# A change to a kernel

A Trainium2 kernel in raw Bass. Each change is traced through the code before it is run; then its result is given, and at the end why.

## The inputs

From the reference program:

~~~python
D_MODEL = 2048
BATCH = 1
SEQ = 256
DEPTH = 1
DEC_BATCH = 1
DEC_SEQ = 64
PAST_LEN = 256
CHUNK = 64
Q_BLOCK = 128
ATT_HEADS = 8
ATT_HD = 64
ATT_WIDTH = ATT_HEADS * 2 * ATT_HD
ROPE_DIM = ATT_HD // 4
ROPE_THETA = 500000.0
SSM_WIDTH = D_MODEL - ATT_WIDTH
SSM_P = 16
SSM_GROUPS = SSM_WIDTH // SSM_P
SSM_N = 64
DT_MIN = 0.001
DT_MAX = 0.1
IN_WIDTH = 3 * ATT_WIDTH + SSM_WIDTH
PEER_HEADS = 8
PEER_KEYS = 128
PEER_EXPERTS = PEER_KEYS * PEER_KEYS
PEER_QDIM = 256
PEER_HALF = PEER_QDIM // 2
PEER_TOPK = 16
PEER_BLOCK = 128
EPS = 1e-6
NEG_INF = -1e30
kernel_name = 'hymba_diffattn_s5_peer_stream_step'
~~~

The reference program's inputs, by name, type and shape:

~~~text
x_prompt: float32 [1, 256, 2048]
x_sample: float32 [1, 64, 2048]
cache_k: float32 [1, 1, 256, 8, 2, 64]
cache_v: float32 [1, 1, 256, 8, 128]
state_ssm_re: float32 [1, 1, 64, 64]
state_ssm_im: float32 [1, 1, 64, 64]
norm1_g: float32 [1, 2048]
w_in: float32 [1, 2048, 4096]
q_norm_g: float32 [1, 64]
k_norm_g: float32 [1, 64]
lambda_q1: float32 [1, 64]
lambda_k1: float32 [1, 64]
lambda_q2: float32 [1, 64]
lambda_k2: float32 [1, 64]
subln_g: float32 [1, 128]
ssm_a_re: float32 [1, 64, 64]
ssm_a_im: float32 [1, 64, 64]
ssm_log_dt: float32 [1, 64]
ssm_b_re: float32 [1, 64, 64, 16]
ssm_b_im: float32 [1, 64, 64, 16]
ssm_c_re: float32 [1, 64, 16, 64]
ssm_c_im: float32 [1, 64, 16, 64]
ssm_d: float32 [1, 1024]
w_glu: float32 [1, 1024, 1024]
b_glu: float32 [1, 1024]
w_out: float32 [1, 2048, 2048]
norm2_g: float32 [1, 2048]
w_peer_q: float32 [1, 2048, 2048]
peer_keys: float32 [1, 8, 2, 128, 128]
peer_u: float32 [1, 16384, 2048]
peer_v: float32 [1, 16384, 2048]
~~~

## The kernel

This version passes the check below. Parts that the changes do not touch are left out, as marked.

~~~python
import math
import numpy as np
import concourse.bass as bass
from concourse import mybir
from contextlib import ExitStack
F32 = mybir.dt.float32
F32R = mybir.dt.float32r
BF16 = mybir.dt.bfloat16
U32 = mybir.dt.uint32
I32 = mybir.dt.int32
ALU = mybir.AluOpType
ACT = mybir.ActivationFunctionType
AX = mybir.AxisListType
P = 128
D = 2048
T_PROMPT, T_SAMPLE = 256, 64
T = T_PROMPT + T_SAMPLE
TILES = [(0, 128), (128, 128), (256, 64)]
NT = len(TILES)
DC = D // P
COLS = 512
BLOCK = 2048
HEADS, HD = 8, 64
# ... lines 24 to 27 left out
CH_PROMPT, CH_SAMPLE = T_PROMPT // STEP, T_SAMPLE // STEP
# ... lines 29 to 31 left out
PH, PK, TOPK = 8, 128, 16
HC = 2 * PH
EPS = 1e-6
LAM_INIT = 0.8 - 0.6 * math.exp(-0.3 * 0)
SLOTS = 4
# ... lines 37 to 40 left out
GCH = PK // GI
GT = 16
TP = T_PROMPT
GTB = TP // GT
PICKS = PH * TOPK
# ... lines 46 to 55 left out
KEYS_OF = [128, 256, 320]
# ... lines 57 to 59 left out
def gate_batches(block):
    blocks, total = GATE_LAST - GATE_FIRST + 1, TP // 4
# ... lines 62 to 71 left out
def build(nc, io):
    ctx = ExitStack()
    def sb(name, shape, dt=F32):
        return ctx.enter_context(nc.sbuf_tensor(name, shape, dt))
    def sem(name):
        return ctx.enter_context(nc.semaphore(name))
    with ctx:
        ring = sb("ring", [P, SLOTS, BLOCK])
        ident = sb("ident", [P, P])
        iota = sb("iota", [P, PK])[:, :]
# ... lines 82 to 86 left out
        h_parts = sb("h_parts", [P, 2, 2, TP], F32R)
        psum = ctx.enter_context(nc.psum_tensor("psum", [P, 8, COLS], F32))
# ... lines 89 to 95 left out
        def at(word, *dims):
            n = math.prod(dims)
            assert word + n <= 29392, (word, dims)
            r = experts[:, word:word + n]
            if len(dims) == 2:
                return r.rearrange("p (a b) -> p a b", a=dims[0])
            if len(dims) == 3:
                return r.rearrange("p (a b c) -> p a b c", a=dims[0], b=dims[1])
            return r
        def spread(ap, *shape):
            return ap.broadcast_to(list(shape))
# ... lines 107 to 119 left out
        os_, ov, orr = stat(HEADS), stat(HEADS), stat(HEADS)
# ... lines 121 to 159 left out
        qkT = at(3072, 16, T)
        ckT, cv = at(8192, HEADS, PAST), at(10240, 2, 1024)
        sm = [at(12288 + 640 * i, 2, T) for i in range(3)]
        wT = at(18432, 2, 3, 128)
        o_tok = [at(w, 1024) for w in (19200, 20480, 21504)]
        sq_o = at(1536, 1024)
        zb = [at(23248 + 320 * i, T) for i in range(3)]
        x2T = at(24272, DC, T)
        sq2 = at(0, 4, T)
        rb2 = at(1280, T)
        ones2 = at(1600, P)
        xn2T = at(5120, DC, T)
        x2_rows = at(10240, D)
        xs_rows = at(20480, D)
        qT = at(17408, HC, T)
        keys = at(22528, D)
        sc = at(10240, NT, D)
        sc2 = at(16384, 4, PK)
        cand, cand2 = at(18432, PH, 256), at(16384, PH, 256)
        eq_k = at(18432, PH * TOPK, TOPK)
        base = 24576
        sv, sif = at(base, NT * HC, TOPK), at(base + 768, NT * HC, TOPK)
        si = at(base + 1536, 4 * TOPK).bitcast(U32).rearrange("p (a b) -> p a b", a=4)
        fv = at(base + 1600, PH, TOPK)
        fp = at(base + 1728, 128).bitcast(U32).rearrange("p (a b) -> p a b", a=PH)
        pa_u, pb_u = at(base + 1856, 128).bitcast(U32), at(base + 1984, 128).bitcast(U32)
        pa, pb = at(base + 2112, PH, TOPK), at(base + 2240, PH, TOPK)
        gs = at(base + 2368, PH)
        gate, pick_i, pick_j = at(base + 2376, NT, 128), at(base + 2760, NT, 128), at(base + 3144, NT, 128)
        def ex(word, n, dt=F32):
            r = experts[:, word:word + n]
            return r if dt == F32 else r.bitcast(dt)
        H = ex(0, max(SECS) * TP).rearrange("p (i t) -> p i t", i=max(SECS))
        gstream = [ex(12288 + GI * TP * i, GI * TP) for i in range(2)]
        acc = ex(16384, DC * TP).rearrange("p (a b) -> p a b", a=DC)
        rows = [ex(20480 + D * i, D) for i in range(3)]
        xs = ex(26624, D)
        accs = ex(26624, D)
        g_stage = [ex(12288 + GT * PK * i, GT * PK) for i in range(2)]
        oneB = [ex(20480 + 1024 * i, 1024).rearrange("p (t j) -> p t j", t=8) for i in range(2)]
        oneA = [ex(22528 + 1024 * i, 1024).rearrange("p (t j) -> p t j", t=8) for i in range(2)]
        gT, iT, jT = (ex(28104 + TP * i, TP) for i in range(3))
# ... lines 202 to 209 left out
        def bank(b, n=COLS):
            return psum[:, b, 0:n]
        names = """consts g1 x0 x1 x2 x3 x_hi1 x_lo1 sq1 ones ss1 rb rbs rbt rtr rst s5in
# ... lines 213 to 215 left out
            qsq hvar hstd q_ok k_ok qk_tr qkT v_out k_out cache zeros
            s_mm s_mx s_exp w_ready w_tr wT pv o_out ovar ostd o_ok o_tr o_hi o_lo
            y_hi y_lo glu_s s_ok s_hi s_lo x_re x2_out sq2 ss2 rb2 std2 rn2 rt2 rst2 x2_tr x2_rows x2_sv xn2 x2_hi x2_lo u2_hi u2_lo
            keys qT sc_mm sc_out gmx gex picks pick_tr iota_ps eqa one gs_mm gs_out gw0 gw1 gm0 gm1
            h_g h_c h_f e_w h_hi h_lo e_o e_acc acc_in x_sv y_out xs_tr xs_rows
            xs_sv eid sid xs_in gr0 gr1 gr2 row_used gelu_s sa_in ys ys_out dve""".split()
        S = {n: sem(n) for n in names}
# ... lines 223 to 234 left out
        CONSTS = [(ident[:, :], io["ident"]), (g2, io["norm2_g"]),
                  (iota, io["iota"].partition_broadcast(P)), (rope, io["rope"]), (qk_g[:, 0, :], io["q_g"].partition_broadcast(P)),
# ... lines 237 to 240 left out
        S5IN = [(prm[:, 2, :], io["log_dt"]), (prm[:, 0, :], io["a_re"]), (prm[:, 1, :], io["a_im"])] + [
            (bcin[:, i, :], io[n]) for i, n in enumerate(("b_re", "b_im", "c_re", "c_im"))]
        ALL_CONSTS = 16 * len(CONSTS)
        def low_of(block):
            if block < B_PQ:
                return "f_lo", 0
            return ("w_lo", B_PQ) if block < B_DVE else ("v_lo", B_DVE)
        x_flat = x_parts[:, :, :, :].rearrange("p a d t -> p (a d t)")
        def both_of(dc):
            r, q = divmod(dc, 4)
            word = DC * T * (q // 2) + 4 * T * r + 2 * TP * (q % 2)
            return x_flat[:, word:word + 2 * TP]
        PQ_ORDER = [4 * r + q for r in PQ_ROWS for q in range(4)]
        xd = x_parts[:, :, :, :].rearrange("p a d t -> p (a d t)").rearrange("p (d c) -> p d c", d=DC)
        LOW_AT = (384, 512, 320)
        def unit_at(u):
            return ATT_AT + 7 * u // 4
        def exps(u):
            return 2 * u
        def score_banks(u):
            return psum[0:TILES[u // HEADS][1], 4:6, 0:T]
        def in_time(ap):
            return ap.rearrange("p (c j) -> p j c", j=STEP)
        def by_step(ap):
            return ap.rearrange("p (j c) -> p j c", j=STEP)
        def kernel_of(g):
            return Tm[:, (g // 16 + 3) % 4, :, g % 16]
        def states_of(ri, par):
            of = slice(64 * par, 64 * par + 64)
            return (HB[ri][of, :, CH * par:CH * par + CH].rearrange("p x (s c) -> p x s c", s=SEGS),
                    HP[of, :, 0:SEG, GP * ri:GP * ri + GP].rearrange("p s c x -> p x s c"))
        def ca_cols(ap):
            return ap.rearrange("p g (j n) -> p g j n", j=STEP)
        def ca_parts(x):
            four, g4 = (P, 4, STEP, SSM_P), slice(4 * x, 4 * x + 4)
            powers = [spread(w[:, :, g4].rearrange("p j g -> p g j").unsqueeze(3), *four) for w in (AJR, AJI)]
            outs = [spread(w.rearrange("p (g n) -> p g n", g=GP)[:, g4].unsqueeze(2), *four) for w in (bcin[:, 2, :], bcin[:, 3, :], nci)]
            return (*powers, *outs)
        @block.sync
        def _(sp):
# ... lines 281 to 290 left out
            for dst, src in CONSTS:
                sp.dma_start(dst, src).then_inc(S["consts"], 16)
# ... lines 293 to 303 left out
            for b in range(N_GLU):
                load("w_glu", b, B_GLU + b)
                if b == 1:
                    sp.wait_ge(S["q_ok"], NT)
                    sp.wait_ge(S["k_ok"], NT)
                    for n, (t0, r) in enumerate(TILES):
# ... lines 310 to 316 left out
            for c in range(2):
                sp.wait_ge(S["in_out"], NT * (4 + c + 1))
                sp.wait_ge(S["in_fold"], 4 + c + 1)
                for n, (t0, r) in enumerate(TILES):
# ... lines 321 to 333 left out
            def turn(source, first, base, i):
                for s in range(SLOTS):
                    src = io[source][bass.ds(i * SLOTS + (first + s), 1)].rearrange("o p n -> (o p) n")
                    name, since = low_of(base + s - SLOTS)
                    sp.wait_ge(S[name], i * (4 * SLOTS) + 4 * (base + s - SLOTS + 1 - since))
                    sp.dma_start(ring[:, s, :], src).then_inc(S[f"slot{s}"], 16)
# ... lines 340 to 365 left out
        def _(pool):
            for dst, src in S5IN:
                pool.dma_start(dst, src).then_inc(S["s5in"], 16)
# ... lines 369 to 419 left out
            pool.dma_start(acc, io["x_tmp"][:, :, 0:TP]).then_inc(S["acc_in"], 16)
# ... lines 421 to 423 left out
            pool.wait_ge(S["gs_mm"], TP // 4)
# ... lines 425 to 431 left out
        def _(act):
# ... lines 433 to 448 left out
            def project_out(c, n):
                (t0, r), m = TILES[n], NT * c + n
# ... lines 451 to 458 left out
                if n < 2:
                    act.activation(dst, bank(m % 4), ACT.Copy, scale=rstd[:, n:n + 1]).then_inc(S["in_out"], 1)
                else:
                    act.activation(dst, psum[64:128, m % 4, :], ACT.Copy, scale=rstd[64:128, 2:3]).then_inc(S["in_out"], 1)
            def state_weights_out(i):
# ... lines 464 to 466 left out
                act.activation(WTs[:, i % 2, :], bank(6 + i % 2), ACT.Copy).then_inc(S["wt"], 1)
            def squares(kind, n):
                r = TILES[n][1]
# ... lines 470 to 477 left out
            def head_std(m):
                r = TILES[m % NT][1]
                act.wait_ge(S["hvar"], m + 1)
                act.activation(hv[0:r, :], hv[0:r, :], ACT.Sqrt).then_inc(S["hstd"], 1)
            def y_out(f):
                k = min(6, GP - 6 * f)
                act.wait_ge(S["y_mm"], -(-(6 * f + k) // 4))
                act.activation(Yb[:, 12 * f:12 * f + 2 * k, :], bank(4 + f % 4, 2 * CH * k).rearrange("p (g c) -> p g c", g=2 * k),
# ... lines 486 to 495 left out
            def heads_T_out(m):
                n, kind, j = m // 4, m // 2 % 2, m % 2
                t0, r = TILES[n]
                act.wait_ge(S["qk_tr"], m + 1)
                act.activation(qkT[:, 8 * kind + 4 * j:8 * kind + 4 * j + 4, t0:t0 + r],
                               bank(4 + m % 4).rearrange("p (a b) -> p a b", a=4)[:, :, 0:r], ACT.Copy).then_inc(S["qkT"], 1)
            def exponentials(u):
                n = u // HEADS
                act.wait_ge(S["s_mx"], u + 1)
                if u == 0:
                    act.wait_ge(S["y_sv0"], 16 * STEP)
                    act.wait_ge(S["y_sv1"], 16 * STEP)
                r, kk = TILES[n][1], KEYS_OF[n]
                for c in range(2):
                    act.activation(sm[u % 3][0:r, c, 0:kk], score_banks(u)[:, c, 0:kk], ACT.Exp, bias=nb[0:r, u % 3, c:c + 1],
                                   scale=HD ** -0.5, accum_out=z[0:r, u % 3, c:c + 1]).then_inc(S["s_exp"], 1)
            def weights_T_out(u):
                n = u // HEADS
                r, kk = TILES[n][1], KEYS_OF[n]
                act.wait_ge(S["w_tr"], u + 1)
                if u >= 2:
                    act.wait_ge(S["pv"], u - 1)
                full = kk // P
                src = bank(6).rearrange("p (a b) -> p a b", a=4)
                act.activation(wT[:, u % 2, 0:full, 0:r], src[:, 0:full, 0:r], ACT.Copy).then_inc(S["wT"], 1)
                if kk % P:
                    act.activation(wT[0:64, u % 2, full, 0:r], src[0:64, full, 0:r], ACT.Copy).then_inc(S["wT"], 1)
            def values_out(u):
                n, h = divmod(u, HEADS)
                r = TILES[n][1]
                act.wait_ge(S["pv"], u + 1)
                act.activation(o_tok[n][0:r, 128 * h:128 * h + 128], psum[0:r, 7, 128 * (u % 2):128 * (u % 2) + 128], ACT.Copy,
                               scale=rz[0:r, u % 3, 0:1]).then_inc(S["o_out"], 1)
            def output_std(n):
                r = TILES[n][1]
                act.wait_ge(S["ovar"], n + 1)
                act.activation(ov[0:r, :], ov[0:r, :], ACT.Sqrt).then_inc(S["ostd"], 1)
            def o_high(m):
                n, j = divmod(m, 2)
                t0, r = TILES[n]
                act.wait_ge(S["o_tr"], m + 1)
                act.wait_ge(S["w_used"], 4 * B_OS)
                act.activation(x_parts[:, 0, 4 * j:4 * j + 4, t0:t0 + r], bank(4 + m % 4).rearrange("p (a b) -> p a b", a=4)[:, :, 0:r],
                               ACT.Copy).then_inc(S["o_hi"], 1)
            def gate_of_y(k):
# ... lines 541 to 543 left out
                act.activation(zb[k % 3], bank((k + 2) % 4, T), ACT.Sigmoid, bias=b_glu[:, k:k + 1]).then_inc(S["glu_s"], 1)
# ... lines 545 to 559 left out
            def x2_rows_out(c):
                act.wait_ge(S["x2_tr"], c + 1)
                act.activation(x2_rows[0:T_SAMPLE, 512 * c:512 * c + 512], psum[0:T_SAMPLE, 5 + c % 2, :], ACT.Copy).then_inc(S["x2_rows"], 1)
# ... lines 563 to 582 left out
            for p in range(16, 4 * B_PQ + 1):
# ... lines 584 to 620 left out
                for u in range(NT * HEADS):
# ... lines 622 to 652 left out
            act.dma_start(io["x2_tmp"], x2_rows[0:T_SAMPLE, :]).then_inc(S["x2_sv"], 16)
            for b in range(2, 5):
                high(B_PQ + b)
            def normed_high(i):
                act.wait_ge(S["w_used"], 4 * (B_PQ + 12 + i) + 4)
                for dc in PQ_ORDER[4 * i:4 * i + 4]:
                    act.wait_ge(S["xn2"], dc + 1)
                    act.activation(both_of(dc)[:, 0:TP], xn2T[:, dc, 0:TP], ACT.Copy).then_inc(S["x2_hi"], 1)
            def queries_out(c):
                act.wait_ge(S["w_used"], 4 * B_PQ + 16 * (c + 1))
                for k in range(4):
                    act.activation(qT[:, 4 * c + k, :], bank(4 * (c % 2) + k, T), ACT.Copy).then_inc(S["qT"], 1)
            def scores_out(c):
# ... lines 666 to 668 left out
                for n, (t0, r) in enumerate(TILES):
                    act.wait_ge(S["sc_mm"], NT * c + n + 1)
                    act.activation(sc[0:r, n, COLS * c:COLS * (c + 1)], psum[0:r, 4 * (c % 2) + n, :], ACT.Copy,
# ... lines 672 to 684 left out
            def gelu(s, k):
                if s == 0:
                    act.wait_ge(S["w_used"], 4 * (a_block(s) + k + 1))
                    act.activation(H[:, k, :], bank(k % 2, TP), ACT.Gelu_apprx_tanh).then_inc(S["h_g"], 1)
# ... lines 689 to 691 left out
            def low_half_out(s, k):
                act.wait_ge(S["w_used"], 4 * (a_block(s) + k + 1))
                act.activation(H[:, k, :], psum[:, k % 2, TP:COLS], ACT.Copy).then_inc(S["h_c"], 1)
# ... lines 695 to 700 left out
            def gates_out(m):
# ... lines 702 to 706 left out
                act.activation(stage, bank(2 + m % 3).rearrange("p (t i) -> p i t", t=4), ACT.Copy).then_inc(S["gs_out"], 1)
                if part == GT // 4 - 1:
                    act.wait_ge(S["gs_out"], m + 1)
# ... lines 710 to 716 left out
            for s in range(SECTIONS):
# ... lines 718 to 720 left out
                for b in range(n):
# ... lines 722 to 737 left out
                    if s == 0 and 1 <= b <= 4:
                        act.wait_ge(S["xs_tr"], b)
                        act.activation(xs_rows[0:T_SAMPLE, 512 * (b - 1):512 * b], psum[0:T_SAMPLE, 2 + b % 2, :], ACT.Copy).then_inc(S["xs_rows"], 1)
                    if s == 0 and b == 5:
                        act.wait_ge(S["xs_rows"], 4)
                        act.dma_start(io["xs_tmp"], xs_rows[0:T_SAMPLE, :]).then_inc(S["xs_sv"], 16)
                    if s == 0 and b in (GATE_EXP, SAMPLE_EXP):
                        for t in (0, 1) if b == GATE_EXP else (2,):
                            r = TILES[t][1]
                            act.wait_ge(S["gmx"], t + 1)
                            act.activation(gate[0:r, t, :], gate[0:r, t, :], ACT.Exp).then_inc(S["gex"], 1)
                    if s == 0:
# ... lines 750 to 754 left out
                        if b == SAMPLE_IDS:
                            act.wait_ge(S["eid"], 1)
                            act.wait_ge(S["picks"], NT)
                            for half in range(2):
                                to, of = slice(64 * half, 64 * half + 64), slice(PICKED * half, PICKED * (half + 1))
                                act.dma_start(ids[to, :], eid[0:T_SAMPLE, of]).then_inc(S["sid"], 16)
                                act.dma_start(gs_[to, :], gate[0:T_SAMPLE, 2, of]).then_inc(S["sid"], 16)
                if s:
                    gelu(s, n - 1)
                for k in range(n):
# ... lines 765 to 774 left out
                    if s == 2 and k == 21:
                        act.wait_ge(S["row_used"], 2 * PICKED)
                        act.dma_start(rows[0][0:T_SAMPLE, :], accs[64:128, :]).then_inc(S["sa_in"], 16)
                        act.dma_start(rows[1][0:T_SAMPLE, :], io["x2_tmp"]).then_inc(S["sa_in"], 16)
                    if s == 2 and k == 28:
                        act.wait_ge(S["ys"], 2)
                        act.dma_start(io["ys"], rows[0][0:T_SAMPLE, :]).then_inc(S["ys_out"], 16)
        @block.vector
        def _(dve):
            chain = Chain(dve, "dve")
            def tt(out, a, b, op):
                return dve.tensor_tensor(out, a, b, op)
            def var_of(dst, src, n):
                return dve.tensor_scalar(dst, src, 1.0 / n, EPS, ALU.mult, ALU.add)
# ... lines 789 to 793 left out
            def x_low(dc):
                dve.wait_ge(S["x_hi1"], dc + 1)
                for to, of in ((slice(384, 640), slice(0, TP)), (slice(T, 384), slice(TP, T))):
# ... lines 797 to 806 left out
            def per_channel(ap):
                return spread(ap.unsqueeze(2), P, GP, SSM_P)
# ... lines 809 to 855 left out
            def more_steps(k):
                shape = (P, k, GP)
                by = (spread(AJR[:, k - 1:k, :], *shape), spread(AJI[:, k - 1:k, :], *shape))
# ... lines 859 to 872 left out
            def weighted_inputs(w):
                ri, g8 = w % 2, slice(8 * (w // 2), 8 * (w // 2) + 8)
                qr, qi = (spread(a[:, 1:9, g8].rearrange("p j g -> p g j").unsqueeze(3), *four) for a in (PWR, PWI))
                br, bi = (spread(grp(a)[:, g8].unsqueeze(2), *four) for a in bbar)
# ... lines 877 to 888 left out
            def norm_factor():
                dve.wait_ge(S["ss1"], 1)
                var_of(rb1[:, 0:T], bank(4, T), D).then_inc(S["rb"], 1)
# ... lines 892 to 895 left out
            def norm_columns():
                dve.wait_ge(S["rtr"], 1)
                dve.tensor_copy(rstd, bank(5, 384).rearrange("p (n k) -> p n k", n=NT)[:, :, 0]).then_inc(S["rst"], 1)
            def inputs_out(c, ks):
# ... lines 900 to 903 left out
                for k in ks:
                    b, dst, half = 4 * c + k, uT[:, 4 * c + k, :].rearrange("p (i c) -> p c i", i=STEP), u_half[:, k, :]
                    chain.add(tt(dst[:, 0:CH_PROMPT, :], psum[:, b, 0:TP].rearrange("p (c i) -> p c i", i=STEP),
                                 rb1[:, 0:TP].rearrange("p (c i) -> p c i", i=STEP), ALU.mult))
                    chain(dve.tensor_copy(half, psum[:, b, TP:T]))
                    chain(tt(half, psum[:, b, T:384], half, ALU.add))
                    tt(dst[:, CH_PROMPT:CH, :], half.rearrange("p (c i) -> p c i", i=STEP),
                       rb1[:, TP:T].rearrange("p (c i) -> p c i", i=STEP), ALU.mult).then_inc(S["u_out"], 1)
            def fold_in(c):
# ... lines 913 to 915 left out
                dve.scalar_tensor_tensor(dst, psum[0:64, m % 4, :], rstd[0:64, 2:3], dst, ALU.mult, ALU.add).then_inc(S["in_fold"], 1)
            def direct_terms():
                four = (P, 4, 16, SSM_P)
                tt(k7_groups, spread(skip.rearrange("p (b g) -> p b g", b=4).unsqueeze(3), *four),
                   spread(dmask.unsqueeze(1).unsqueeze(1), *four), ALU.mult).then_inc(S["k7o"], 1)
            def own_products(i):
# ... lines 922 to 924 left out
                tt(two, bank(4 + i).rearrange("p (b g n) -> p b g n", b=2, g=16), two, ALU.add).then_inc(S["k7o"], 1)
            def segment_powers():
                chain.add(dve.tensor_copy(pw_r[:, 0, :], a8r[:, 0:GP]))
                chain(dve.tensor_copy(pw_i[:, 0, :], a8n[:, GP:]))
                for k in (1, 2, 4):
                    by = (spread(pw_r[:, k - 1:k, :], P, k, GP), spread(pw_i[:, k - 1:k, :], P, k, GP))
# ... lines 931 to 935 left out
            def state_inputs_out(grp6):
# ... lines 937 to 940 left out
                dve.tensor_copy(FS.rearrange("p c (r g) -> p r g c", r=2)[:, :, 6 * grp6:6 * grp6 + k, :],
                                bank(4 + grp6 % 2, 480).rearrange("p (r g c) -> p r g c", r=2, c=CH)[:, :, 0:k, :]).then_inc(S["fs"], 1)
# ... lines 943 to 953 left out
            def state_step(i):
                by = [spread(a.unsqueeze(1), P, SEGS, 2 * GP) for a in (a8r, a8n)]
# ... lines 956 to 962 left out
            def carry_inside(s):
                inner = (P, SEG - 1, 2 * GP)
                carried(HP[:, s, 1:SEG, :], HP[:, s, 1:SEG, :], spread(HP[:, s, 0:1, :], *inner), AR[:, 0:SEG - 1, :], AN[:, 0:SEG - 1, :], far1, far2)
# ... lines 966 to 977 left out
            def head_sums(kind, n):
                r = TILES[n][1]
# ... lines 980 to 982 left out
            def heads_normed(kind, n):
                r = TILES[n][1]
# ... lines 985 to 989 left out
                    dve.wait_ge(S["tz"], 3)
                chain(dve.reciprocal(hr[0:r, :], hv[0:r, :]))
                chain(tt(v, v, spread(hr[0:r, :].unsqueeze(2), *heads), ALU.mult))
                chain(tt(v, v, spread(qk_g[0:r, kind, :].unsqueeze(1), *heads), ALU.mult))
                a, b = v[:, :, 0:8], v[:, :, 8:16]
                cosr, sinr = (spread(rope[0:r, n, 8 * i:8 * i + 8].unsqueeze(1), r, 16, 8) for i in range(2))
                m = [rt[0:r, k, :].rearrange("p (h d) -> p h d", d=8) for k in range(4)]
                for k, (e, f) in enumerate(((a, cosr), (b, sinr), (b, cosr), (a, sinr))):
                    chain.add(tt(m[k], e, f, ALU.mult))
                chain.wait()
                chain.add(tt(a, m[0], m[1], ALU.subtract))
                chain(tt(b, m[2], m[3], ALU.add))
                dve.sem_inc(S[("q_ok", "k_ok")[kind]], 1)
            def y_low(dc):
                dve.wait_ge(S["y_hi"], dc + 1)
                dve.wait_ge(S["w_used"], 121 + dc // 2)
                tt(x_parts[:, 1, dc, :], yT[:, dc, :], x_parts[:, 0, dc, :].bitcast(F32), ALU.subtract).then_inc(S["y_lo"], 1)
            def unseen_keys():
                dve.wait_ge(S["qkT"], 12)
                for n in range(2):
                    dve.memset(psum[0:64, 4:6, KEYS_OF[n] - 64:KEYS_OF[n]], -1.0e30).then_inc(S["zeros"], 1)
            def score_max(u):
                n = u // HEADS
                dve.wait_ge(S["s_mm"], u + 1)
                if u >= 3:
                    dve.wait_ge(S["s_exp"], exps(u - 2))
                r, kk = TILES[n][1], KEYS_OF[n]
                chain(dve.tensor_reduce(mx[0:r, u % 3, :], score_banks(u)[:, :, 0:kk], AX.X, ALU.max))
                dve.tensor_scalar(nb[0:r, u % 3, :], mx[0:r, u % 3, :], -HD ** -0.5, None, ALU.mult).then_inc(S["s_mx"], 1)
            def head_weights(u):
                n = u // HEADS
                r, kk, b = TILES[n][1], KEYS_OF[n], u % 3
                if u >= 3:
                    dve.wait_ge(S["o_out"], u - 2)
                dve.wait_ge(S["s_exp"], exps(u + 1))
                chain(dve.reciprocal(rz[0:r, b, :], z[0:r, b, :]))
                chain(dve.scalar_tensor_tensor(kappa[0:r, b:b + 1], z[0:r, b, 0:1], nlam[0:r], rz[0:r, b, 1:2], ALU.mult, ALU.mult))
                dve.scalar_tensor_tensor(sm[b][0:r, 0, 0:kk], sm[b][0:r, 1, 0:kk], kappa[0:r, b:b + 1], sm[b][0:r, 0, 0:kk],
                                         ALU.mult, ALU.add).then_inc(S["w_ready"], 1)
            def output_sums(n):
                r = TILES[n][1]
                o = o_tok[n][0:r, :]
                dve.wait_ge(S["o_out"], HEADS * (n + 1))
                chain(tt(sq_o[0:r, :], o, o, ALU.mult))
                chain(dve.tensor_reduce(os_[0:r, :], sq_o[0:r, :].rearrange("p (h d) -> p h d", h=HEADS), AX.X, ALU.add))
                var_of(ov[0:r, :], os_[0:r, :], 2 * HD).then_inc(S["ovar"], 1)
            def outputs_normed(n):
                r = TILES[n][1]
                o = o_tok[n][0:r, :].rearrange("p (h d) -> p h d", h=HEADS)
# ... lines 1039 to 1041 left out
                chain(tt(o, o, spread(orr[0:r, :].unsqueeze(2), r, HEADS, 2 * HD), ALU.mult))
                tt(o, o, spread(sub_g[0:r].unsqueeze(1), r, HEADS, 2 * HD), ALU.mult).then_inc(S["o_ok"], 1)
            def o_low(m):
                n, j = divmod(m, 2)
                t0, r = TILES[n]
                dve.wait_ge(S["o_hi"], m + 1)
                tt(x_parts[:, 1, 4 * j:4 * j + 4, t0:t0 + r], bank(4 + m % 4).rearrange("p (a b) -> p a b", a=4)[:, :, 0:r],
# ... lines 1049 to 1055 left out
            def residual(t):
# ... lines 1057 to 1059 left out
                for k in range(4):
                    if t >= 4:
                        dve.wait_ge(S["x2_out"], 4 * c + k + 1)
                    tt(x2T[:, 4 * c + k, :], bank((k + 2) % 4, T), x2T[:, 4 * c + k, :], ALU.add).then_inc(S["x2_out"], 1)
# ... lines 1064 to 1067 left out
            for p in range(4 * B_PQ):
# ... lines 1069 to 1152 left out
                for u in range(NT * HEADS):
# ... lines 1154 to 1173 left out
            var_of(rb2, bank(4, T), D).then_inc(S["rb2"], 1)
# ... lines 1175 to 1177 left out
            for dc in range(DC):
                dve.scalar_tensor_tensor(xn2T[:, dc, :], x2T[:, dc, :], g2[:, dc:dc + 1], rb2, ALU.mult, ALU.mult).then_inc(S["xn2"], 1)
                if dc == 3:
                    dve.wait_ge(S["rt2"], 1)
                    dve.tensor_copy(rstd[:, 0:2], bank(7, 256).rearrange("p (n k) -> p n k", n=2)[:, :, 0]).then_inc(S["rst2"], 1)
                    dve.tensor_copy(rstd[0:T_SAMPLE, 2:3], psum[0:T_SAMPLE, 7, 256:257]).then_inc(S["rst2"], 1)
            def normed_low(i):
                for k in range(4 * i, 4 * i + 4):
                    dc = PQ_ORDER[k]
                    dve.wait_ge(S["x2_hi"], k + 1)
                    tt(both_of(dc)[:, TP:], xn2T[:, dc, 0:TP], both_of(dc)[:, 0:TP].bitcast(F32), ALU.subtract).then_inc(S["x2_lo"], 1)
# ... lines 1189 to 1202 left out
            for c in range(4):
                for n, (t0, r) in enumerate(TILES):
# ... lines 1205 to 1209 left out
                    top16(r, lambda k: sc[0:r, n, PK * (4 * c + k):PK * (4 * c + k + 1)], lambda k: sv[0:r, HC * n + 4 * c + k, :],
                          lambda k: si[0:r, k, :], lambda k: sc2[0:r, k, :], 4)
                    chain(dve.tensor_copy(sif[0:r, at_c], si[0:r]))
            def picks_of(n):
                r = TILES[n][1]
                four = (r, PH, TOPK, TOPK)
                s4 = sv[0:r, HC * n:HC * (n + 1)].rearrange("p (h c) k -> p h c k", c=2)
                f4 = sif[0:r, HC * n:HC * (n + 1)].rearrange("p (h c) k -> p h c k", c=2)
                chain(tt(cand[0:r].rearrange("p h (a b) -> p h a b", a=TOPK), spread(s4[:, :, 0, :].unsqueeze(3), *four),
                         spread(s4[:, :, 1, :].unsqueeze(2), *four), ALU.add))
                top16(r, lambda k: cand[0:r, k, :], lambda k: fv[0:r, k, :], lambda k: fp[0:r, k, :],
                      lambda k: cand2[0:r, k, :], PH)
                tt(gate[0:r, n, :].rearrange("p (h k) -> p h k", h=PH), fv[0:r], spread(fv[0:r, :, 0:1], r, PH, TOPK),
                   ALU.subtract).then_inc(S["gmx"], 1)
                fpu = fp[0:r].rearrange("p h k -> p (h k)")
                chain(dve.tensor_scalar(pa_u[0:r], fpu, 4, None, ALU.logical_shift_right))
                chain(dve.tensor_scalar(pb_u[0:r], fpu, 15, None, ALU.bitwise_and))
                for c, (pu, pf, pick) in enumerate(((pa_u, pa, pick_i), (pb_u, pb, pick_j))):
                    flat = pf[0:r].rearrange("p h k -> p (h k)")
                    chain(dve.tensor_copy(flat, pu[0:r]))
                    chain(tt(eq_k[0:r], spread(iota[0:r, 0:TOPK].unsqueeze(1), r, PH * TOPK, TOPK),
                             spread(flat.unsqueeze(2), r, PH * TOPK, TOPK), ALU.is_equal))
                    e4 = eq_k[0:r].rearrange("p (h k) a -> p h k a", h=PH)
                    chain(tt(e4, e4, spread(f4[:, :, c, :].unsqueeze(2), *four), ALU.mult))
                    chain(dve.tensor_reduce(pick[0:r, n, :], eq_k[0:r], AX.X, ALU.add))
            def gates_of(n):
                r = TILES[n][1]
                dve.wait_ge(S["gex"], n + 1)
                g3 = gate[0:r, n, :].rearrange("p (h k) -> p h k", h=PH)
                chain(dve.tensor_reduce(gs[0:r], g3, AX.X, ALU.add))
                chain(dve.reciprocal(gs[0:r], gs[0:r]))
                tt(g3, g3, spread(gs[0:r].unsqueeze(2), r, PH, TOPK), ALU.mult).then_inc(S["picks"], 1)
                dve.wait_ge(S["picks"], n + 1)
            picks_of(0)
            picks_of(1)
            gates_of(0)
            gates_of(1)
            dve.tensor_copy(psum[:, 7, 0:PK], iota).then_inc(S["iota_ps"], 1)
            dve.wait_ge(S["pick_tr"], 2)
            for n in range(2):
                for k, dst in enumerate((gT, iT, jT)):
                    chain.add(dve.tensor_copy(dst[:, P * n:P * (n + 1)], psum[:, 4 + n, 128 * k:128 * (k + 1)]))
            chain.wait()
            dve.wait_ge(S["iota_ps"], 1)
            dve.wait_ge(S["xs_sv"], 16)
            all_keys = spread(psum[:, 7, 0:PK].unsqueeze(1), P, 8, PK)
            eqA = psum[:, 5:7, :].rearrange("p b (t j) -> p (b t) j", t=4)
            for e in range(TP // 8):
                eight = slice(8 * e, 8 * e + 8)
                jj, ii, gg = (spread(w[:, eight].unsqueeze(2), P, 8, PK) for w in (jT, iT, gT))
                if e >= 2:
                    dve.wait_ge(S["gs_mm"], 2 * (e - 1))
                if e:
                    dve.wait_ge(S["one"], 2 * e)
                tt(eqA, all_keys, ii, ALU.is_equal).then_inc(S["eqa"], 1)
                tt(oneB[e % 2], all_keys, jj, ALU.is_equal).then_inc(S["one"], 1)
                dve.wait_ge(S["eqa"], e + 1)
                tt(oneA[e % 2], eqA, gg, ALU.mult).then_inc(S["one"], 1)
            picks_of(2)
            chain(dve.scalar_tensor_tensor(eid_f[0:T_SAMPLE, :], pick_i[0:T_SAMPLE, 2, :], float(PK), pick_j[0:T_SAMPLE, 2, :], ALU.mult, ALU.add))
            dve.tensor_copy(eid[0:T_SAMPLE, :], eid_f[0:T_SAMPLE, :]).then_inc(S["eid"], 1)
            gates_of(2)
            def low(b, q):
                dve.wait_ge(S["w_hi"], 4 * b + q + 1)
                tt(w_parts[:, q, 1, :], ring[:, b % SLOTS, 512 * q:512 * (q + 1)], w_parts[:, q, 0, :].bitcast(F32),
                   ALU.subtract).then_inc(S["v_lo"], 1)
            def weighted(s, k):
                g = SEC_AT[s] + k
                c = g // GI
                h = H[:, k, :].rearrange("p (b t) -> p b t", t=GT)
                if g % GI == 0:
                    dve.wait_ge(S[f"gm{c % 2}"], 16 * (c // 2 + 1))
                dve.wait_ge(S["h_g"], g + 1)
                gate_k = gstream[c % 2].rearrange("p (b i t) -> p b i t", i=GI, t=GT)[:, :, g % GI, :]
                tt(h, h, gate_k, ALU.mult).then_inc(S["e_w"], 1)
            def folded(s, k):
                dve.wait_ge(S["h_c"], SEC_AT[s] - SEC_AT[1] + k + 1)
                tt(H[:, k, :], bank(k % 2, TP), H[:, k, :], ALU.add).then_inc(S["h_f"], 1)
# ... lines 1288 to 1302 left out
            def evacuate(s, p):
# ... lines 1304 to 1309 left out
                if s == 0:
                    dve.tensor_copy(a, bank(b)).then_inc(S["e_acc"], 1)
                else:
                    tt(a, bank(b), a, ALU.add).then_inc(S["e_acc"], 1)
            weighted(0, 0)
            for s in range(SECTIONS):
# ... lines 1316 to 1331 left out
                for k in range(SECS[s]):
# ... lines 1333 to 1349 left out
                    if s == 2 and k == 25:
                        y, old = rows[0][0:T_SAMPLE, :], rows[1][0:T_SAMPLE, :]
                        dve.wait_ge(S["sa_in"], 32)
                        tt(y, y, accs[0:T_SAMPLE, :], ALU.add).then_inc(S["ys"], 1)
# ... lines 1354 to 1358 left out
        def _(pe):
# ... lines 1360 to 1364 left out
            def input_columns(b, dc, q, column):
                c = slice(column, column + 128)
                pe.matmul(psum[:, b, 0:384], w_parts[:, q, 0, c], xd[:, dc, 0:384], start=dc == 0, stop=False)
                pe.matmul(psum[:, b, 0:TP], w_parts[:, q, 0, c], xd[:, dc, 384:640], start=False, stop=False)
                return pe.matmul(psum[:, b, 0:T], w_parts[:, q, 1, c], xd[:, dc, 0:T], start=False, stop=dc == DC - 1)
            def token_rows(c, dc, q):
                for n, (t0, r) in enumerate(TILES):
# ... lines 1372 to 1378 left out
                    o = bank(m % 4)
# ... lines 1380 to 1389 left out
            def norm_sums(first, end):
                pe.wait_ge(S["ones"], 1)
                for k in range(4 * first, 4 * end):
                    if k % 4 == 0:
                        pe.wait_ge(S["sq1"], k // 4 + 1)
                    ins = pe.matmul(bank(4, T), ones1, sq1[:, k, :], start=k == 0, stop=k == DC - 1)
                if end == 4:
                    ins.then_inc(S["ss1"], 1)
            def norm_turned():
                pe.wait_ge(S["consts"], ALL_CONSTS)
                pe.wait_ge(S["rbt"], 1)
                for n in range(NT):
                    ins = pe.transpose(psum[:, 5, 128 * n:128 * n + 128], rb1[:, 128 * n:128 * n + 128], ident[:, :])
                ins.then_inc(S["rtr"], 1)
            def own_kernels(gp):
# ... lines 1405 to 1409 left out
                out = psum[:, 4 + gp // 16, 32 * (gp % 16):32 * (gp % 16) + 32]
# ... lines 1411 to 1414 left out
            def state_matrices(i):
                if i >= 2:
                    pe.wait_ge(S["wt"], i - 1)
                for k in range(4):
                    ins = pe.transpose(psum[:, 6 + i % 2, 128 * k:128 * k + 128], WX[k % 2][:, 2 * i + k // 2, :], ident[:, :])
                ins.then_inc(S["wt_tr"], 1)
            def state_inputs(i):
# ... lines 1422 to 1429 left out
                for k in range(8):
# ... lines 1431 to 1433 left out
                    ins = pe.matmul(psum[64 * par:64 * par + 64, 4 + gp // 6 % 2, at_o:at_o + CH],
                                    WTs[:, i % 2, at_w:at_w + 64], UG[:, 2 * gp + par, :], start=True, stop=True)
                ins.then_inc(S["f_mm"], 1)
            def pair_outputs(gp):
# ... lines 1438 to 1450 left out
                out = psum[:, 4 + fill % 4, 2 * CH * (gp % 6):2 * CH * (gp % 6) + 2 * CH]
# ... lines 1452 to 1457 left out
            def heads_T(m):
                n, kind, j = m // 4, m // 2 % 2, m % 2
                r = TILES[n][1]
# ... lines 1461 to 1465 left out
                for k in range(4):
                    h = 4 * j + k
                    ins = pe.transpose(psum[:, 4 + m % 4, 128 * k:128 * k + r], (q_tok, k_tok)[kind][0:r, n, 128 * h:128 * h + 128], ident[0:r, 0:r])
                ins.then_inc(S["qk_tr"], 1)
            def gated_columns(c, dc, q):
                for k in range(4):
                    if dc == 0 and c == 0:
                        pe.wait_ge(S["in_out"], (15, 16, 17, 18)[k])
                        pe.wait_ge(S["in_fold"], (5, 5, 5, 6)[k])
                    if dc == 0 and c == 1:
                        pe.wait_ge(S["glu_s"], k + 1)
                    ins = product(bank((k + 2) % 4, T), q, 128 * k, lambda p: x_parts[:, p, dc, :], dc == 0, dc == 7)
                ins.then_inc(S["w_used"], 1)
            def mixed_columns(t, dc, q):
                for k in range(4):
                    if dc % 8 == 0:
                        if t == 0:
                            pe.wait_ge(S["glu_s"], 4 + k + 1)
                        else:
                            pe.wait_ge(S["x2_out"], 4 * (t - 1) + k + 1)
                    ins = product(bank((k + 2) % 4, T), q, 128 * k, lambda p: x_parts[:, p, dc, :], dc % 8 == 0, dc % 8 == 7)
                ins.then_inc(S["w_used"], 1)
            def scores(u):
                n, h = divmod(u, HEADS)
                (t0, r), kk, out = TILES[n], KEYS_OF[n], score_banks(u)
                if u == 0:
                    pe.wait_ge(S["zeros"], 2)
                if u:
                    pe.wait_ge(S["s_exp"], exps(u))
                if u == 2 * HEADS:
                    pe.wait_ge(S["cache"], 48)
                for c in range(2):
                    hp = slice(64 * c, 64 * c + 64)
                    q = qkT[hp, h, t0:t0 + r]
                    if n < 2:
                        pe.matmul(out[:, c, 0:kk - 64], q, qkT[hp, 8 + h, 0:kk - 64], start=True, stop=True)
                        ins = pe.matmul(out[64:128, c, kk - 64:kk], qkT[hp, h, t0 + 64:t0 + 128], qkT[hp, 8 + h, kk - 64:kk], start=True, stop=True)
                    else:
                        pe.matmul(out[:, c, 0:PAST], q, ckT[hp, h, :], start=True, stop=True)
                        ins = pe.matmul(out[:, c, PAST:kk], q, qkT[hp, 8 + h, t0:t0 + r], start=True, stop=True)
                ins.then_inc(S["s_mm"], 1)
            def key_blocks(n):
                return [min(P, KEYS_OF[n] - a) for a in range(0, KEYS_OF[n], P)]
            def copies(u):
                return u + max(0, u - 2 * HEADS)
            def weights_T(u):
                n, r = u // HEADS, TILES[u // HEADS][1]
                pe.wait_ge(S["w_ready"], u + 1)
                if u:
                    pe.wait_ge(S["wT"], copies(u))
                for k, w in enumerate(key_blocks(n)):
                    ins = pe.transpose(psum[0:w, 6, 128 * k:128 * k + r], sm[u % 3][0:r, 0, 128 * k:128 * k + w], ident[0:r, 0:r])
                ins.then_inc(S["w_tr"], 1)
            def values(u):
                (n, h), b = divmod(u, HEADS), u % 2
                r, blocks = TILES[n][1], key_blocks(n)
                own = v_tok[h // 4]
                cc = slice(128 * (h % 4), 128 * (h % 4) + 128)
                pe.wait_ge(S["wT"], copies(u + 1))
                if u in (0, HEADS // 2):
                    pe.wait_ge(S["in_fold"], 5 + (u > 0))
                if u:
                    pe.wait_ge(S["o_out"], u)
                for k, w in enumerate(blocks):
                    if n < 2:
                        v = own[0:w, k, cc]
                    else:
                        v = cv[0:w, k, 128 * h:128 * h + 128] if k < 2 else own[0:w, 2, cc]
                    ins = pe.matmul(psum[0:r, 7, 128 * b:128 * b + 128], wT[0:w, b, k, 0:r], v, start=k == 0, stop=k == len(blocks) - 1)
                ins.then_inc(S["pv"], 1)
            def outputs_T(m):
                n, j = divmod(m, 2)
                r = TILES[n][1]
                pe.wait_ge(S["o_ok"], n + 1)
                if m == 0:
                    pe.wait_ge(S["s_exp"], exps(NT * HEADS))
                    pe.wait_ge(S["wT"], copies(NT * HEADS))
                if m == 3:
                    pe.wait_ge(S["o_out"], NT * HEADS)
                if m >= 4:
                    pe.wait_ge(S["o_lo"], m - 3)
                for k in range(4):
                    h = 4 * j + k
                    ins = pe.transpose(psum[:, 4 + m % 4, 128 * k:128 * k + r], o_tok[n][0:r, 128 * h:128 * h + 128], ident[0:r, 0:r])
                ins.then_inc(S["o_tr"], 1)
            def norm2_sums(k):
# ... lines 1552 to 1555 left out
                pe.matmul(bank(4, T), ones2, sq2[:, k % 4, :], start=k == 0, stop=k == DC - 1).then_inc(S["ss2"], 1)
            def sample_rows(c):
# ... lines 1558 to 1560 left out
                for k in range(4):
                    ins = pe.transpose(psum[0:T_SAMPLE, 5 + c % 2, 128 * k:128 * k + 128], x2T[:, 4 * c + k, T_PROMPT:T], ident[:, :])
                ins.then_inc(S["x2_tr"], 1)
            for p in range(4 * B_PQ):
# ... lines 1565 to 1610 left out
                for u in range(NT * HEADS):
# ... lines 1612 to 1624 left out
            def norm2_turned():
                pe.wait_ge(S["rn2"], 1)
                for n, (t0, r) in enumerate(TILES):
                    ins = pe.transpose(psum[0:r, 7, 128 * n:128 * n + 128], rb2[:, t0:t0 + r], ident[:, :])
                ins.then_inc(S["rt2"], 1)
            def key_scores(c):
# ... lines 1631 to 1633 left out
                for n, (t0, r) in enumerate(TILES):
                    for j in range(4):
                        hc = 4 * c + j
                        ins = pe.matmul(psum[0:r, 4 * (c % 2) + n, 128 * j:128 * j + 128], qT[:, hc, t0:t0 + r],
                                        keys[:, 128 * hc:128 * (hc + 1)], start=True, stop=True)
                    ins.then_inc(S["sc_mm"], 1)
            for c in range(4):
                for b in range(4):
                    if c and b == 1:
                        key_scores(c - 1)
                    for q in range(4):
# ... lines 1645 to 1647 left out
                        for k in (2, 3, 0, 1):
# ... lines 1649 to 1655 left out
                            ins = product(psum[:, 4 * (c % 2) + k, 0:T], q, 128 * k, lambda p: x_parts[:, p, PQ_ORDER[4 * b + q], :],
# ... lines 1657 to 1665 left out
            def spread_gates(m):
                pe.wait_ge(S["one"], 2 * (m // 2 + 1))
                if m >= 3:
                    pe.wait_ge(S["gs_out"], m - 2)
                for t in range(4):
                    k = 4 * (m % 2) + t
                    ins = pe.matmul(psum[:, 2 + m % 3, PK * t:PK * (t + 1)], oneB[m // 2 % 2][:, k, :], oneA[m // 2 % 2][:, k, :],
                                    start=True, stop=True)
                ins.then_inc(S["gs_mm"], 1)
            def hidden(s, i, b, waits, gates=()):
                for q in range(4):
# ... lines 1677 to 1680 left out
                    for d in range(4):
# ... lines 1682 to 1691 left out
                        if s == 0:
                            ins = product(bank(b % 2, TP), q, 128 * d, lambda p: both_of(dc)[:, TP * p:TP * p + TP], dc == 0, dc == DC - 1)
                        else:
                            pe.matmul(bank(b % 2), w_parts[:, q, 0, 128 * d:128 * d + 128], both_of(dc), start=dc == 0, stop=False)
                            ins = pe.matmul(bank(b % 2, TP), w_parts[:, q, 1, 128 * d:128 * d + 128], both_of(dc)[:, 0:TP],
# ... lines 1697 to 1701 left out
            def outputs(s, i, k, first=False, last=False):
                pe.wait_ge(S["h_lo"], i * 4 + (SEC_AT[s] + k + 1))
                for q in range(4):
                    pe.wait_ge(S["v_lo"], i * 16 + (4 * (b_block(s) + k - B_DVE) + q + 1))
                    for n in range(2):
# ... lines 1707 to 1711 left out
                        out = bank((2 * q + n + 2) % 8)
# ... lines 1713 to 1719 left out
            def residual_rows():
                pe.wait_ge(S["acc_in"], 16)
                for q in range(4):
                    for n in range(2):
                        for d in range(4):
                            pe.matmul(psum[:, (2 * q + n + 2) % 8, 128 * d:128 * d + 128], acc[:, 4 * q + d, 128 * n:128 * n + 128],
                                      ident[:, :], start=False, stop=False)
            for s in range(SECTIONS):
                n = SECS[s]
                if s == 0:
                    for b in range(n):
# ... lines 1731 to 1733 left out
                        if 1 <= b <= 4:
                            if b >= 3:
                                pe.wait_ge(S["xs_rows"], b - 2)
                            for k in range(4):
                                ins = pe.transpose(psum[0:T_SAMPLE, 2 + b % 2, 128 * k:128 * k + 128], xn2T[:, 4 * (b - 1) + k, T_PROMPT:T], ident[:, :])
                            ins.then_inc(S["xs_tr"], 1)
                        if b == GATE_EXP + 2:
                            for t in range(2):
                                pe.wait_ge(S["picks"], t + 1)
                                for k, of in enumerate((gate, pick_i, pick_j)):
                                    ins = pe.transpose(psum[:, 4 + t, 128 * k:128 * (k + 1)], of[:, t, :], ident[:, :])
                                ins.then_inc(S["pick_tr"], 1)
                        if b == 5:
                            pe.wait_ge(S["xs_rows"], 4)
                    pe.wait_ge(S["gs_out"], TP // 4)
# ... lines 1749 to 1773 left out
def kernel(**inputs):
# ... lines 1775 to 1781 left out
    rope = np.zeros((P, NT, 16), np.float32)
    for n, (t0, r) in enumerate(TILES):
        rope[:r, n, 0:8] = np.cos(ang[t0:t0 + r])
        rope[:r, n, 8:16] = np.sin(ang[t0:t0 + r])
    dmask = np.zeros((P, SSM_P), np.float32)
    dmask[P - SSM_P:] = np.eye(SSM_P)
    skip = np.concatenate([np.zeros((P - SSM_P, GROUPS), np.float32), a["ssm_d"][0].reshape(GROUPS, SSM_P).T])
    u = a["peer_u"][0].reshape(PK, P, DC, P)
    arrays = {
        "xT": x.T.reshape(DC, P, T).transpose(1, 0, 2), "ident": np.eye(P, dtype=np.float32), "iota": np.arange(P, dtype=np.float32), "rope": rope.reshape(P, -1),
# ... lines 1792 to 1800 left out
        "cache_k": a["cache_k"][0, 0].reshape(PAST, HEADS, P).transpose(2, 1, 0),
# ... lines 1802 to 1806 left out
        "peer_u": u.transpose(0, 3, 2, 1).reshape(PK, P, BLOCK),
        "peer_v": a["peer_v"][0].reshape(PK, P, BLOCK),
# ... lines 1809 to 1812 left out
    io = {k: nc.dram_tensor(f"in_{k}", v.shape, F32, kind="ExternalInput").ap() for k, v in arrays.items()}
    outs = {"yT": (P, DC, TP), "ys": (T_SAMPLE, D), "k_all": (T, 1024), "v_all": (T, 1024), "states": (P, 2, 2 * GP)}
    for k, shape in outs.items():
        io[k] = nc.dram_tensor(f"out_{k}", shape, F32, kind="ExternalOutput").ap()
    for k, shape in (("u_tmp", (1024, T)), ("y_tmp", (1024, T)), ("x_tmp", (P, DC, T)), ("x2_tmp", (T_SAMPLE, D)), ("xs_tmp", (T_SAMPLE, D))):
        io[k] = nc.dram_tensor(k, shape, F32, kind="Internal").ap()
    io["g_tmp"] = nc.dram_tensor("g_tmp", (GCH, P, GTB, GI * GT), F32, kind="Internal").ap()
# ... lines 1820 to 1823 left out
    kp, ks = (k[s].reshape(1, 1, -1, HEADS, 2, HD) for s in (slice(0, T_PROMPT), slice(T_PROMPT, T)))
    vp, vs = (v[s].reshape(1, 1, -1, HEADS, 2 * HD) for s in (slice(0, T_PROMPT), slice(T_PROMPT, T)))
    y = np.ascontiguousarray(yT.reshape(P, 4, 2, COLS).transpose(2, 0, 1, 3).reshape(T_PROMPT, D))
    return (y[None], ys[None], kp, vp, st[0, 0], st[0, 1], ks, vs, st[1, 0], st[1, 1])
~~~

## The check

Each version is built for the chip and then run in the instruction-level simulator with its race detector on. The run must end, and the outputs must be finite and agree with the reference within bounds. A version can fail by a data race, a semaphore race, a deadlock, NaN or inf, wrong values, a read of memory that it has not written, or a refusal by the build. The simulator fills memory that was never written with NaN and refuses most reads of bytes that still belong to an earlier tile. The race detector takes semaphore waits and drains, with what follows from them, as order. Queue order serves between TensorE's matmuls and transposes, except in the row-tile case below; on another engine it does not order a compute instruction's write after an earlier compute instruction's read, whatever the distance. It also counts as data races, when nothing orders them, two engines on one PSUM bank and 32-partition quadrant, reads included; two matmuls from different row tiles of one tiling mode into one bank and quadrant; and two Pool instructions in which different Q7 cores both read or both write the same 16 partitions, the cores being counted from each operand's start partition. A wait on an engine's compute instruction covers its earlier compute instructions. Most reads of SBUF or PSUM bytes last written under another tensor's name are refused, padding included.

## Change 1, to the kernel above

~~~diff
--- before.py
+++ after.py
@@ -258,7 +258,12 @@
         def exps(u):
             return 2 * u
         def score_banks(u):
-            return psum[0:TILES[u // HEADS][1], 4:6, 0:T]
+            n = u // HEADS
+            if n == 2:
+                return psum[0:T_SAMPLE, 4:6, 0:T]
+            return psum[:, 4:6, 256 * (u % 2):256 * (u % 2) + KEYS_OF[n]]
+        def weight_columns(u, k):
+            return 128 * k + (256 * (u % 2) if u < 2 * HEADS else 0)
         def in_time(ap):
             return ap.rearrange("p (c j) -> p j c", j=STEP)
         def by_step(ap):
@@ -516,7 +521,7 @@
                 if u >= 2:
                     act.wait_ge(S["pv"], u - 1)
                 full = kk // P
-                src = bank(6).rearrange("p (a b) -> p a b", a=4)
+                src = bank(6).rearrange("p (a b) -> p a b", a=4)[:, weight_columns(u, 0) // P:]
                 act.activation(wT[:, u % 2, 0:full, 0:r], src[:, 0:full, 0:r], ACT.Copy).then_inc(S["wT"], 1)
                 if kk % P:
                     act.activation(wT[0:64, u % 2, full, 0:r], src[0:64, full, 0:r], ACT.Copy).then_inc(S["wT"], 1)
@@ -1006,8 +1011,7 @@
                 tt(x_parts[:, 1, dc, :], yT[:, dc, :], x_parts[:, 0, dc, :].bitcast(F32), ALU.subtract).then_inc(S["y_lo"], 1)
             def unseen_keys():
                 dve.wait_ge(S["qkT"], 12)
-                for n in range(2):
-                    dve.memset(psum[0:64, 4:6, KEYS_OF[n] - 64:KEYS_OF[n]], -1.0e30).then_inc(S["zeros"], 1)
+                dve.memset(psum[0:64, 4:6, :].rearrange("p b (k c) -> p b k c", k=4)[:, :, :, 64:128], -1.0e30).then_inc(S["zeros"], 1)
             def score_max(u):
                 n = u // HEADS
                 dve.wait_ge(S["s_mm"], u + 1)
@@ -1489,8 +1493,10 @@
                 n, h = divmod(u, HEADS)
                 (t0, r), kk, out = TILES[n], KEYS_OF[n], score_banks(u)
                 if u == 0:
-                    pe.wait_ge(S["zeros"], 2)
-                if u:
+                    pe.wait_ge(S["zeros"], 1)
+                if 2 <= u <= 2 * HEADS:
+                    pe.wait_ge(S["s_exp"], exps(u - (n < 2)))
+                if u > 2 * HEADS:
                     pe.wait_ge(S["s_exp"], exps(u))
                 if u == 2 * HEADS:
                     pe.wait_ge(S["cache"], 48)
@@ -1511,10 +1517,13 @@
             def weights_T(u):
                 n, r = u // HEADS, TILES[u // HEADS][1]
                 pe.wait_ge(S["w_ready"], u + 1)
-                if u:
+                if n < 2 and u >= 2:
+                    pe.wait_ge(S["wT"], copies(u - 1))
+                if n == 2:
                     pe.wait_ge(S["wT"], copies(u))
                 for k, w in enumerate(key_blocks(n)):
-                    ins = pe.transpose(psum[0:w, 6, 128 * k:128 * k + r], sm[u % 3][0:r, 0, 128 * k:128 * k + w], ident[0:r, 0:r])
+                    at_k = weight_columns(u, k)
+                    ins = pe.transpose(psum[0:w, 6, at_k:at_k + r], sm[u % 3][0:r, 0, 128 * k:128 * k + w], ident[0:r, 0:r])
                 ins.then_inc(S["w_tr"], 1)
             def values(u):
                 (n, h), b = divmod(u, HEADS), u % 2
@@ -1524,8 +1533,8 @@
                 pe.wait_ge(S["wT"], copies(u + 1))
                 if u in (0, HEADS // 2):
                     pe.wait_ge(S["in_fold"], 5 + (u > 0))
-                if u:
-                    pe.wait_ge(S["o_out"], u)
+                if u >= 2:
+                    pe.wait_ge(S["o_out"], u - 1)
                 for k, w in enumerate(blocks):
                     if n < 2:
                         v = own[0:w, k, cc]
~~~

### Trace

**Step 1. The hunks in order.**
- `score_banks(u)`: for tiles 0 and 1, a column window of banks 4 and 5, at 0 or 256 by parity of `u`, width `KEYS_OF[n]`; tile 2 keeps columns 0:320 on 64 partitions. New `weight_columns(u, k)` gives bank 6 columns.
- `weights_T_out`: the source starts at block 0 or 2 of bank 6.
- `unseen_keys`: one memset over partitions 0:64, banks 4 and 5; `zeros` now ends at 1.
- `scores`: waits `zeros` 1; no `s_exp` wait at u = 1; for 2..15 waits `exps(u - 1)`; at 16 and later waits `exps(u)`.
- `weights_T`: for u = 2..15 waits `copies(u - 1)`; none at u = 0, 1; tile 2 as before. Output columns shift in bank 6.
- `values`: `o_out` wait becomes u - 1, from u = 2; bank 7.

**Step 2. Window addresses.** For u = 0, `psum[:, 4:6, 0:128]`; u = 1, 256:384; u = 8, 0:256; u = 9, 256:512; u = 16, 0:320. All stay within 512 columns. `TILES[0]` and `TILES[1]` have 128 rows, so the full partition range equals the old one. `score_max` takes `score_banks(u)[:, :, 0:kk]` and the exponentials take `score_banks(u)[:, c, 0:kk]`, both inside the window. The byte ranges of neighbouring heads are disjoint.

**Step 3. Does the single memset cover the unseen keys in each window?** The view `"p b (k c) -> p b k c"` with k = 4 has c = 128, so columns 64:128, 192:256, 320:384 and 448:512 are set on partitions 0:64. Tile 0 needs 64:128 of its window: 64:128 and 320:384. Tile 1 needs 192:256 of its window: 192:256 and 448:512. For u = 0 the matmuls write 0:64 on all rows and 64:128 only on partitions 64:128, leaving the mask. At u = 8 the first matmul covers 0:192 and replaces the old 64:128 mask, as it should; 192:256 on the lower rows survives. At u = 9 columns 256:448 are written and 448:512 stays. Tile 2 overwrites 0:320 on rows 0:64. The operand is fp32 in PSUM with three free dimensions, written by VectorE, which may write 4-byte elements there. Its one increment meets `wait_ge(S["zeros"], 1)`. Values here come out right.

**Step 4. Bank 6 addresses.** `weight_columns(1, 0)` = 256, and `src` begins at 256 // 128 = 2. `src[:, 0:full, 0:r]` with full = 1 reads 256:384. At u = 9, blocks go to 256 and 384, and blocks 2 and 3 are read. At u = 16, offset 0, blocks at 0, 128, 256 with w = 64 for the third: as before. Transposes and copies match.

**Step 5. Can `scores(1)` write while `score_max(0)` reads?** The old `if u:` made `scores(1)` wait for `s_exp` at 2, which follows `s_mx` 1, which follows the reduce of u = 0. In the new code neither condition `2 <= u <= 2 * HEADS` nor `u > 2 * HEADS` holds at u = 1, so `scores(1)` has no wait of its own. VectorE starts `tensor_reduce(mx..., score_banks(0)...)` once `s_mm` is 1: it reads banks 4 and 5, all four quadrants, columns 0:128. PE writes banks 4 and 5, all quadrants, columns 256:384. The bytes differ, but the Trainium skill's PSUM page states that disjoint columns of one bank × quadrant still collide between two engines, and that guarding must be by bank × quadrant. The check counts that as a data race.

**Step 6. Could an unseen call in the PE loop restore the order?** The loops over `range(NT * HEADS)` are left out. `weights_T(0)` sitting ahead of `scores(1)` on PE would order them, because its `w_ready` 1 comes after `s_exp` 2. The printed buffers bear on this: `sm[u % 3]`, `mx[:, u % 3]` and `nb[:, u % 3]` are three deep, and `score_max(u)` guards with `exps(u - 2)`. That is shaped for a maximum of u issued before `head_weights(u - 1)`. If VectorE issues `score_max(u + 1)` ahead of `head_weights(u)`, then PE must issue `scores(u + 1)` ahead of `weights_T(u)`, or the passing version would stall on `w_ready`. So a pipelined loop leaves the pair open. The exact order remains unseen, but these depths point to that one.

**Step 7. A middle trip, u = 5.** `scores(5)` waits for `s_exp` at `exps(4)` = 8, so the exponentials of heads 0..3 are done. Head 4's reduce and its two `Exp` reads raise `s_exp` from 8 to 10 and are not covered. `scores(5)` writes 256:384 of banks 4 and 5 while `score_max(4)` on VectorE or `exponentials(4)` on ScalarE reads 0:128 there. If the preceding PE call is `weights_T(3)`, it waits `w_ready` 4, which needs `s_exp` 8 only. Nothing printed orders the pair. A second pairing would arise too unless the left-out loops order it: the waits inside VectorE's `score_max(5)` are `s_mm` 6 and `exps(3)` = 6, and by these alone it could read banks 4 and 5 while ScalarE still reads head 4's scores. Two readers on different engines in one bank and quadrant are also counted.

**Step 8. Bank 6.** `weights_T(5)` waits `w_ready` 6 and `copies(4)` = 4, meaning the copies of heads 0..3. `weights_T_out(4)` may still be reading block 0 of bank 6 while PE writes block 2. Only `values(4)`, waiting `copies(5)`, would order them if it came earlier on PE; that position is in the left-out loop. This stays possible.

**Step 9. Bank 7.** `values(5)` waits `o_out` 4, so `values_out(4)` can be reading columns 0:128 while PE writes 128:256. The wait for `copies(6)` covers `values_out(4)` only if ScalarE issued it before `weights_T_out(5)`; that order is unseen. The `start=True` of `values(5)` clears bits over the whole bank, but group 4 is already closed by `pv`, so no sum is lost.

**Step 10. Transition to tile 2 and progress.** `scores(16)` waits `exps(16)` = 32, so all earlier reads are done before columns 0:320 are overwritten. `weights_T(16)` waits `copies(16)` = 16. `values(16)` waits `o_out` 15, with the same bank question as step 9. All changed semaphore targets are lower than or equal to the old ones, and `zeros` matches its producer, so no new stall appears.

**Step 11. Weighing.** Addresses, masks and values close, and no wait becomes unreachable. The fault expected first is the PE write of `scores(1)` into banks 4 and 5 against VectorE's read of head 0 in the same banks and quadrants, followed by ScalarE's exponentials, then banks 6 and 7. The forecast is a PSUM bank conflict reported as a data race. The reservation is the unseen loop order.

Verdict before the run: it fails with a data race (chance of passing: 4 in 100).

### Result

The version failed with a data race.

~~~text
PsumBankConflict: PSUM bank conflict (core 0): DVE READ(psum) and the earlier PE WRITE(psum) both use PSUM bank 4, partitions 0-31, and nothing orders them: the earlier instruction is PE instruction #1560 and engine DVE is only synchronized with PE instructions through #1551.
Prior Instruction I-12877 :  PE Matmult out=[dt.float32@psum_set+2304:[[4096, 128], [1, 64]]] in=[dt.float32@experts_set+5952:[[29392, 64], [1, 64]], dt.float32@experts_set+3392:[[29392, 64], [1, 128]]] start_tensor_calc=True stop_tensor_calc=True tile_size=(64, 128) tile_position=(0, 0) 
Current Instruction I-6871 : DVE TensorReduce wait:S[s_mm]>=1 out=[dt.float32@small_set+822:[[1024, 128], [1, 2]]] in=[dt.float32@psum_set+2048:[[4096, 128], [512, 2], [1, 128]]] op=AluOpType.max axis=AxisListType.X  update:S[dve]++1
~~~

## Trying a fix

Step 5 found it: PE #1560 is `scores(1)` at psum word 2304, bank 4 column 256; DVE I-6871 is `score_max(0)` from word 2048, synchronized only through #1551. With these loosened waits, parity must choose banks, not columns; steps 8 and 9 need likewise. Different row tiles of one tiling mode that share a bank and quadrant need a wait or an explicit drain.

~~~diff
--- before.py
+++ after.py
@@ -262,7 +262,11 @@
             if n == 2:
                 return psum[0:T_SAMPLE, 4:6, 0:T]
-            return psum[:, 4:6, 256 * (u % 2):256 * (u % 2) + KEYS_OF[n]]
-        def weight_columns(u, k):
-            return 128 * k + (256 * (u % 2) if u < 2 * HEADS else 0)
+            return psum[:, 4 + u % 2, :].rearrange("p (c k) -> p c k", c=2)[:, :, 0:KEYS_OF[n]]
+        def weight_bank(u):
+            return 6 + (u % 2 if u < 2 * HEADS else 0)
+        def value_window(u):
+            if u < 2 * HEADS:
+                return psum[:, 6 + u % 2, 256:384]
+            return psum[0:T_SAMPLE, 7, 128 * (u % 2):128 * (u % 2) + 128]
         def in_time(ap):
             return ap.rearrange("p (c j) -> p j c", j=STEP)
@@ -522,5 +526,5 @@
                     act.wait_ge(S["pv"], u - 1)
                 full = kk // P
-                src = bank(6).rearrange("p (a b) -> p a b", a=4)[:, weight_columns(u, 0) // P:]
+                src = bank(weight_bank(u)).rearrange("p (a b) -> p a b", a=4)
                 act.activation(wT[:, u % 2, 0:full, 0:r], src[:, 0:full, 0:r], ACT.Copy).then_inc(S["wT"], 1)
                 if kk % P:
@@ -530,5 +534,5 @@
                 r = TILES[n][1]
                 act.wait_ge(S["pv"], u + 1)
-                act.activation(o_tok[n][0:r, 128 * h:128 * h + 128], psum[0:r, 7, 128 * (u % 2):128 * (u % 2) + 128], ACT.Copy,
+                act.activation(o_tok[n][0:r, 128 * h:128 * h + 128], value_window(u), ACT.Copy,
                                scale=rz[0:r, u % 3, 0:1]).then_inc(S["o_out"], 1)
             def output_std(n):
@@ -1502,4 +1506,7 @@
                     pe.wait_ge(S["cache"], 48)
                 for c in range(2):
+                    if c and n < 2:
+                        ins.then_inc(S["zeros"], 1)
+                        pe.wait_ge(S["zeros"], u + 2)
                     hp = slice(64 * c, 64 * c + 64)
                     q = qkT[hp, h, t0:t0 + r]
@@ -1518,11 +1525,10 @@
                 n, r = u // HEADS, TILES[u // HEADS][1]
                 pe.wait_ge(S["w_ready"], u + 1)
-                if n < 2 and u >= 2:
-                    pe.wait_ge(S["wT"], copies(u - 1))
+                if 2 <= u <= 2 * HEADS:
+                    pe.wait_ge(S["o_out"], u - 1)
                 if n == 2:
                     pe.wait_ge(S["wT"], copies(u))
                 for k, w in enumerate(key_blocks(n)):
-                    at_k = weight_columns(u, k)
-                    ins = pe.transpose(psum[0:w, 6, at_k:at_k + r], sm[u % 3][0:r, 0, 128 * k:128 * k + w], ident[0:r, 0:r])
+                    ins = pe.transpose(psum[0:w, weight_bank(u), 128 * k:128 * k + r], sm[u % 3][0:r, 0, 128 * k:128 * k + w], ident[0:r, 0:r])
                 ins.then_inc(S["w_tr"], 1)
             def values(u):
@@ -1534,6 +1540,6 @@
                 if u in (0, HEADS // 2):
                     pe.wait_ge(S["in_fold"], 5 + (u > 0))
-                if u >= 2:
-                    pe.wait_ge(S["o_out"], u - 1)
+                if n == 2:
+                    pe.wait_ge(S["o_out"], u)
                 for k, w in enumerate(blocks):
                     if n < 2:
@@ -1541,5 +1547,5 @@
                     else:
                         v = cv[0:w, k, 128 * h:128 * h + 128] if k < 2 else own[0:w, 2, cc]
-                    ins = pe.matmul(psum[0:r, 7, 128 * b:128 * b + 128], wT[0:w, b, k, 0:r], v, start=k == 0, stop=k == len(blocks) - 1)
+                    ins = pe.matmul(value_window(u), wT[0:w, b, k, 0:r], v, start=k == 0, stop=k == len(blocks) - 1)
                 ins.then_inc(S["pv"], 1)
             def outputs_T(m):
~~~

Neighbouring heads now use banks 4 and 5 alternately, and 6 and 7 alternately for weights and values; the memset already masks the needed columns. The counted `zeros` wait separates the two row tiles within each bank. Reuse waits cover head u - 2, and tile 2 keeps its layout. The main risk is the `o_out` wait, now earlier in `weights_T`: it could deadlock if the left-out loops delay `values` by two heads, which is unlikely. Chance of passing: 80 in 100.

The patched version passed the check.

The run confirms that the patch cures the fault: adjacent heads of tiles 0 and 1 use different banks, and each reuse waits for head `u - 2`. It does not prove each hunk alone, and the patched version was not run on a chip. In each head of tiles 0 and 1 it makes PE wait for the first row tile before it starts the second. The forecast guessed at the left-out loops; with them, the check found no deadlock.

## Why change 1 failed

The deciding rule goes by bank and 32-partition quadrant, not by byte, as the check states and the Trainium skill's PSUM page measures. Before the change, `if u:` with `exps(u)` kept `scores(1)` behind the reads of head 0. On a chip, accesses that overlap in time would be harmed: the page reports `PSUM_COLLISION`, status 1004 and wrong reads for such pairs, disjoint columns included.

The trace in hindsight. Step 5 decided it. One sentence of step 2 is too broad: the byte ranges of neighbouring heads are disjoint only within tiles 0 and 1. Heads 15 and 16 share columns 256:320, and the heads of tile 2 all use 0:320; step 10 covers the first case by its wait. This does not touch the verdict.

Step 6 inferred the left-out loop order from the three-deep buffers. The message settles the question for u = 1: nothing orders that write of `scores(1)` with the reduce.

Step 8's "Only `values(4)`" is also too strong. `w_ready` 6 follows `exponentials(5)`, so it would cover `weights_T_out(4)` too if ScalarE issued that copy first; that order is unseen.

Steps 7, 8 and 9 named further pairs in banks 4 and 5, bank 6 and bank 7. The failing run stopped at the first pair, so it does not show these, and all three steps also rest on the order of the left-out loops. The patched version separates neighbouring heads of tiles 0 and 1 by bank, and for tile 2 it waits `exps(u)`, `copies(u)` and `o_out` at u.

To carry over. When a change double-buffers PSUM inside one bank and loosens a wait to match, check every access by another engine, read or write, by bank and 32-partition quadrant, starting at the first trip that lost its wait.
